# A change to a kernel

A Trainium2 kernel in Tile. Each change is traced through the code before it is run; then its result is given, and at the end why.

## The inputs

From the reference program:

~~~python
D_MODEL = 1024
BATCH = 1
SEQ = 512
DEPTH = 2
DEC_BATCH = 8
DEC_SEQ = 4
PAST_LEN = 2048
PAGE_SIZE = 128
HEAD_DIM = 64
N_MIXERS = 2
N_A_LAYERS = (DEPTH + 1) // 2
N_B_LAYERS = DEPTH // 2
WINDOWS = (128, 512, 2048)
DILATIONS = (1, 4, 16)
N_GROUPS = 3
GROUP_HEADS = 4
A_HEADS = N_GROUPS * GROUP_HEADS
A_KEYS = WINDOWS[0] // DILATIONS[0] + 1
A_QKV = 3 * A_HEADS * HEAD_DIM
A_OUT = GROUP_HEADS * HEAD_DIM
Q_BLOCK = 128
N_MEM = 256
MEM_HEADS = 4
MEM_W = MEM_HEADS * HEAD_DIM
RWKV_W = 3 * D_MODEL // 4
RWKV_HEADS = RWKV_W // HEAD_DIM
LORA_DECAY = 64
LORA_A = 64
C_SHIFT = 3 * RWKV_W + LORA_DECAY + LORA_A
GN_EPS = 64e-5
A_GATE = A_OUT + MEM_W
A_IN = A_QKV + MEM_W + A_GATE
B_GATE = RWKV_W + MEM_W
B_IN = C_SHIFT + MEM_W + B_GATE
N_BUCKETS = 32
MAX_DISTANCE = WINDOWS[-1]
RMS_EPS = 1e-6
NEG_INF = -1e30
SCALE = HEAD_DIM ** -0.5
kernel_name = "hybrid_dilated_rwkv7_memory_decoder_step"
~~~

The reference program's inputs, by name, type and shape:

~~~text
x_prompt: float32 [1, 512, 1024]
x_sample: float32 [8, 4, 1024]
mem_prompt: float32 [1, 256, 1024]
cache_mem_kv: float32 [2, 8, 256, 2, 4, 64]
cache_win0: float32 [1, 8, 128, 2, 4, 64]
cache_win1: float32 [1, 8, 512, 2, 4, 64]
cache_win2: float32 [1, 8, 2048, 2, 4, 64]
state_wkv: float32 [1, 8, 12, 64, 64]
state_shift: float32 [1, 8, 2432]
norm_pre: float32 [2, 1024]
norm_post: float32 [2, 1024]
norm_mem: float32 [2, 1024]
w_mem_kv: float32 [2, 1024, 512]
rel_bias: float32 [32, 12]
w_in_a: float32 [1, 1024, 3072]
w_out_a: float32 [1, 512, 1024]
w_in_b: float32 [1, 1024, 3712]
w_out_b: float32 [1, 1024, 1024]
rwkv_mu: float32 [1, 2432]
rwkv_w0: float32 [1, 768]
rwkv_w_up: float32 [1, 64, 768]
rwkv_a0: float32 [1, 768]
rwkv_a_up: float32 [1, 64, 768]
rwkv_k_k: float32 [1, 768]
rwkv_k_a: float32 [1, 768]
rwkv_r_k: float32 [1, 12, 64]
rwkv_ln_w: float32 [1, 768]
rwkv_ln_b: float32 [1, 768]
~~~

## The kernel

This version passes the check below. Parts that the changes do not touch are left out, as marked.

~~~python
import math
from contextlib import ExitStack
import numpy as np
import concourse.bass as bass
import concourse.bacc as bacc
import concourse.tile as tile
from concourse import mybir
import concourse.bass_utils as bass_utils
from bass_rust import DependencyClass, DependencyInfo, DependencyReason
F32 = mybir.dt.float32
SYNC = DependencyInfo(DependencyClass.Sync, DependencyReason.DATA)
F32R = mybir.dt.float32r
# ... lines 13 to 15 left out
PSUM = bass.MemoryType.PSUM
DRAM = bass.MemoryType.DRAM
TMPB = 6
WLV = (2, 3, 4, 7)
# ... lines 20 to 22 left out
HB = 3
RAWB = 2
RAWO = 3
XRB = 14
OFF = {0.0: 0, 8.0: 0, 9.0: -200, 10.0: -200}
ET = mybir.EngineType
D, A, G = ET.DVE, ET.Activation, ET.Pool
MENG = set(), set(), set()
PROGS = ('wpxwwpxwpxwpxPxwPswPxxsPxPssWwPPWsWPsWss', 'xrxxPIWrPIWxPsrsIWPsrxWaaxPasabxasbaPxbaPPsasbbIsbb', 'brermrArAmABmBBABmABAmBmABmmAmBme')
LOP = (0, 3, 4)
WOB = 10
DU = 2
GEARLY = 7
LAT = [5.27, 4.95, 0.91, 0.04, 5.79, 2.87, 1.13, 1.6, 1.9, 0.42, 3.14]
RANK = [6, 7, 7, 2, 2, 2.5, 4, 8.5]
RHO, DEBT = 0.35, 0.54
LOD = [6, 0]
OZ = 2
SEARLY = [1, 2]
SBANK = 'q'
NEND = 3
RRES = 10.5
KB = 6
# ... lines 46 to 51 stand in the diff
NT = 544
HF = 272
HALF = (slice(0, HF), slice(HF, NT))
PART = (slice(0, 256), slice(256, NT))
SCALE = 0.125
NEG = -1e30
N_BUCKETS, MAX_DISTANCE = 32, 2048
GORD = (1, 2, 0)
def _bucket(dist):
    dist = np.asarray(dist)
    exact = N_BUCKETS // 2
    d = np.maximum(dist, 1).astype(np.float32)
    large = exact + (np.log(d / np.float32(exact)) / np.float32(math.log(MAX_DISTANCE / exact))
                     * np.float32(N_BUCKETS - exact)).astype(np.int32)
    return np.where(dist < exact, dist, np.minimum(large, N_BUCKETS - 1))
def _constants():
    c = {}
    c["ident"] = np.eye(128, dtype=np.float32)
    ohp = np.zeros((33, 9, 256), np.float32)
    for m in range(9):
        for x in range(255):
            n = 127 - x
            if m < 7:
# ... lines 75 to 127 left out
    st, tt = np.arange(64)[:, None], np.arange(64)[None, :]
    c["mk"] = np.tile(np.concatenate([st < tt, st <= tt], 1).astype(np.float32), (2, 1))
    st, tt = np.arange(32)[:, None], np.arange(32)[None, :]
    mk = np.concatenate([st < tt, st <= tt], 1).astype(np.float32)
    same = np.tile(st // 4 == tt // 4, (1, 2))
# ... lines 133 to 141 left out
    c["same"] = np.tile(np.eye(32, dtype=np.float32), (4, 4))
# ... lines 143 to 152 left out
class Stream:
    def __init__(self, rank, gen, dense, ready):
        self.rank, self.gen, self.dense, self.ready = rank, gen, dense, ready
        self.need, self.begun = None, False
class Flow:
    def __init__(self, tc):
        self.tc, self.now, self.debt, self.streams, self.events = tc, 0.0, 0.0, [], {}
    def spawn(self, rank, gen, dense=False):
        self.streams.append(Stream(rank, gen, dense, self.now))
    def done(self, name, delay=0.0):
        self.events[name] = self.now + delay
    def pick(self):
        for s in self.streams:
            if s.need in self.events:
                s.ready, s.need = max(s.ready, self.events[s.need]), None
        can = [s for s in self.streams if s.need is None]
        if any(s.begun for s in can):
            can = [s for s in can if s.begun or not s.dense]
        soon = min(s.ready for s in can)
        self.now = max(self.now, soon)
        ready = [s for s in can if s.ready <= self.now]
        first = min(ready, key=lambda s: s.rank)
        dense = [s for s in ready if s.dense]
# ... lines 176 to 178 left out
    def run(self):
        while self.streams:
            s = self.pick()
            try:
                with self.tc.high_priority(OFF[s.rank]) if OFF.get(s.rank) else ExitStack():
                    r = next(s.gen)
# ... lines 185 to 187 left out
            if r is None or isinstance(r, str):
# ... lines 189 to 191 left out
            s.ready = self.now + r[1]
            s.begun = s.dense
            self.debt = min(max(self.debt + (-r[0] if s.dense else RHO * r[0]), -DEBT), 4 * DEBT)
    def last(self, engine=mybir.EngineType.PE):
        return next(i for i in reversed(self.tc.nc.cur_bb.bb.instructions) if i.engine == engine)
class Ctx:
    pass
def _device(tc, I, O):
    nc = tc.nc
    es = ExitStack()
    def pool(stack, name, bufs=1, space=None, side=None):
        kw = {} if space is None else {"space": space}
        if side is not None:
# ... lines 205 to 210 left out
    pn = pool(es, "norm", 2)
# ... lines 212 to 223 left out
    def ps_zs(name):
        return psum[0].tile([128, 1024], F32, tag="zs", bufs=1, name=name)
    def ps_c(tag, name, bufs=1):
        return psum[0].tile([128, 512], F32, tag=tag, bufs=bufs, name=name)
# ... lines 228 to 241 left out
    def by_turns(token, engine=ET.PE):
        tc.stamp_issue_order_token(next(i for i in reversed(nc.cur_bb.bb.instructions) if i.engine == engine), token)
    def split_piece(src, name, hl=None, lo_eng=nc.gpsimd, raw=None):
        if raw is None:
            raw = pw.tile([128, 512], F32, tag="raw", bufs=RAWB, name=f"raw_{name}")
        if src is not None:
            nc.sync.dma_start(raw, src)
        if hl is None:
# ... lines 250 to 258 left out
    def mm1(ps, hi, lo, xh, xl, n, first, last):
        nc.tensor.matmul(ps[:, :n], hi, xh, start=first, stop=False)
        nc.tensor.matmul(ps[:, :n], lo, xh, start=False, stop=False)
        nc.tensor.matmul(ps[:, :n], hi, xl, start=False, stop=last)
# ... lines 263 to 267 left out
    def add_squares(acc, sq, n, first, last):
        for i in (0, 256, 128) if n > 256 else (0, 128):
            w = min(128, n - i)
            nc.tensor.matmul(acc[0:w, i // 128:i // 128 + 1], sq[:, i:i + w], ones[:, 0:1],
                             start=first and i == 0, stop=last and i == 128)
    def rstd_begin(acc, n, name, eps=1e-6):
        nb = (n + 127) // 128
        rv = pn.tile([128, 2, 3], F32, tag="rv", name=f"rv_{name}")
        nc.vector.memset(rv[:, 0], 1.0)
        for i in range(nb):
            w = min(128, n - 128 * i)
            if w < 128 or i == 0:
                e = i + 1 if w < 128 else n // 128
                nc.vector.tensor_scalar(rv[0:w, 0, i:e], acc[0:w, i:e], 1.0 / 1024, eps, ALU.mult, ALU.add)
        nc.gpsimd.tensor_tensor(rv[:, 1, 0:nb], rv[:, 0, 0:nb], mhalf.to_broadcast([128, nb]), ALU.pow)
        return rv
    def rstd_mid(rv, n, name):
        nb = (n + 127) // 128
        rvx = pn.tile([128, 3, 128], F32, tag="rvx", bufs=1, name=f"rvx_{name}")
        nc.scalar.copy(rvx[:, 0:nb], rv[:, 1, 0:nb, None].to_broadcast([128, nb, 128]))
        return rvx
    def rstd_end(rvx, n, ps, out=None):
# ... lines 290 to 292 left out
        if out is None:
            return ps[:, :n]
        nc.scalar.copy(out, ps[:, :n])
    def rstd_of(acc, n, bank, name, out=None, eps=1e-6):
        return rstd_end(rstd_mid(rstd_begin(acc, n, name, eps), n, name), n, bank(f"rs_{name}"), out)
# ... lines 298 to 302 left out
    def memory_in(l, pm, hl):
        mh, ml = hl[:, 0], hl[:, 1]
        sq = []
        for i in range(2):
            m = pm.tile([128, 4, 256], F32, tag="mraw", bufs=2 - l, name=f"mraw{l}{i}")
            nc.sync.dma_start(m, I["mem"][:, 4 * i:4 * i + 4])
            for k in range(4):
# ... lines 310 to 313 left out
                if l:
                    by_turns("after", A)
                    by_turns("after", D)
                if k % 2:
                    yield
            if l == 0:
                nc.scalar.activation(m, m, AF.Square)
                sq.append(m)
        if l == 0:
# ... lines 323 to 326 left out
            rstd_of(acc, 256, lambda name: ps_c("so", name), "m", rsm)
    def memory_kv(l, mh, ml, pm, kvpool, ws=None, bank=None):
        kT[l] = kvpool.tile([128, 2, 256], F32, name=f"mkT{l}")
        vM[l] = kvpool.tile([128, 2, 256], F32, name=f"mvM{l}")
        for mt in range(4):
# ... lines 332 to 340 left out
            nc.sync.dma_start(O["memkv"][l, mt], dst)
            yield
            if mt >= 2:
                pt = bank[:, (mt - 2) * 256:] if bank is not None else ps_q(f"mvp{l}{mt}")
# ... lines 345 to 377 left out
    def proj(wsrc, name, evac, w=None):
        for _ in proj_steps(wsrc, name, evac, w):
            pass
    nc.sync.dma_start(pv, I["pv"])
    first, second, sums = [], [], []
    with ExitStack() as pro:
# ... lines 384 to 391 left out
        for h in range(2):
            x = xs[h]
            sq = []
            for i in range(2):
                if h == 0:
                    first.append(split_piece(None, f"a18{i}", lo_eng=nc.vector, raw=raws[i]))
                else:
                    second.append(split_piece(None, f"a19{i}", raw=raws[2 + i]))
# ... lines 400 to 404 left out
                sq.append(pm.tile([128, 4, HF], F32, tag="sq", bufs=2, name=f"sq{h}{i}"))
# ... lines 406 to 409 left out
            sums.append(sq[0])
# ... lines 411 to 418 left out
        for h in range(2):
# ... lines 420 to 422 left out
            rv = rstd_begin(acc, HF, f"x0{h}")
            nc.scalar.copy(xx[h], rv[:, 0])
            rstd_end(rstd_mid(rv, HF, f"x0{h}"), HF, ps_s(f"rs_x0{h}"), rs[0][h])
            nc.vector.tensor_tensor(o[:, 2:4, HALF[h]], o[:, 2:4, HALF[h]],
                                    rs[0][h][:, None, :].to_broadcast([128, 2, HF]), ALU.mult)
# ... lines 428 to 430 left out
    def qkv_column(kind, g, f):
# ... lines 432 to 450 left out
        nc.sync.dma_start(O["win"][kind - 1, g, f], t)
# ... lines 452 to 467 left out
    def cross(l, qm, o, o0, get):
        kv = get("kv", f"kv{l}")
        if kv is not None:
# ... lines 471 to 473 left out
        for f in range(2):
            for qb in range(4):
                n = f"x{l}{f}{qb}"
                if l:
                    S = ps_zs(f"S{n}")
# ... lines 479 to 497 left out
                pt = ps_q(f"pt{n}") if l else ps_c("so", f"pt{n}")
                for j in range(4):
                    nc.tensor.transpose(pt[:, j * 128:j * 128 + 128], P[:, j // 2, (j % 2) * 128:(j % 2) * 128 + 128], ident)
                PT = get("xPT", f"PT{n}")
# ... lines 502 to 519 left out
        for bg in range(2):
            n = f"y{l}{bg}"
            S = ps_zs(f"S{n}") if l else ps_s(f"S{n}")
            kx = []
            for i in range(2):
                t = get("cc", f"kx{n}{i}")
                b = bg * 4 + 2 * i
                kx.append(t.rearrange("p (b f r) -> p b f r", b=2, f=2))
# ... lines 528 to 541 left out
            pt = ps_q(f"pt{n}") if l else ps_c("so", f"pt{n}")
            for j in range(2):
                nc.tensor.transpose(pt[:, j * 128:j * 128 + 128], P[:, j * 128:j * 128 + 128], ident)
            PT = get("xPT", f"PT{n}")[:, 0:2]
# ... lines 546 to 549 left out
            for i in range(2):
                t = get("cc", f"vx{n}{i}")
                b = bg * 4 + 2 * i
                vx.append(t.rearrange("p (b k c) -> p b k c", b=2, k=2))
# ... lines 554 to 560 left out
            nc.vector.tensor_tensor(om, po[:, 0:256].rearrange("p (h d) -> p h d", h=4),
                                    hmask[:, :, None].to_broadcast([128, 4, 64]), ALU.mult)
            yield 0.6, 1.0
            pt = ps_q(f"sel{n}") if l else ps_c("so", f"sel{n}")
# ... lines 565 to 569 left out
    with ExitStack() as pb:
        pm = pool(pb, "mem", 1, side="right")
        hl = pm.tile([128, 2, 8, 256], F32R, name="mhl0")
        for _ in memory_in(0, pm, hl):
            pass
        for _ in memory_kv(0, hl[:, 0], hl[:, 1], pm, pk0):
# ... lines 576 to 589 left out
        for _ in cross(0, o[:, 2:4], o, 2, get0):
# ... lines 591 to 647 left out
    def attention(f, pat):
# ... lines 649 to 679 left out
        def sums(c, Ps):
            PT = []
            for hh in range(2):
                P, n = Ps[hh], f"{f}{c}{hh}"
                PT.append(pat.tile([128, 4, 128], F32, tag="PT", bufs=2, name=f"PT{n}"))
# ... lines 685 to 689 left out
            parts = [(g, g + 1, slice(0, 128)) for g in (1, 2)]
# ... lines 691 to 698 left out
        before = None
# ... lines 700 to 747 left out
    def sample_turn(bg):
        P = sP[bg]
        PT = P[:, 0:1152].rearrange("p (j q) -> p j q", q=128)
# ... lines 751 to 759 left out
    def sample_values(bg):
        PT = sP[bg][:, 0:1152].rearrange("p (j q) -> p j q", q=128)
# ... lines 762 to 824 left out
    def bank(h):
        return ps_c("so", "ssz1") if h else ps_o("ssz0")
    acc, rp, rx, wo, wide, xr, ready = [bank(0), bank(1)], [None, None], [None, None], [], [], {}, {}
# ... lines 828 to 832 left out
    def output_piece():
        mt = len(wo)
        if mt < 8:
            src, eng = I["w_out_a"][mt // 2][:, mt % 2 * 512:mt % 2 * 512 + 512], nc.vector if mt in WLV else nc.gpsimd
# ... lines 837 to 852 left out
    half = {}
    def first_half(mt):
        half[mt] = target(0, mt)
# ... lines 856 to 872 left out
        ready[h, mt] = sq
# ... lines 874 to 947 left out
    order = {"p": (first_half(mt) for mt in range(4)), "P": (product(h, mt) for h in range(2) for mt in range(8)), "w": iter(output_piece, 0), "W": iter(memory_piece, 0),
             "I": memory_in(1, po_, memb), "r": rstd1(), "a": begin(0), "b": normal(0), "A": begin(1), "B": normal(1),
             "e": early(), "s": sums(), "x": x_in()}
    for k, prog in enumerate(PROGS):
        with tc.manual_schedule(engines={ET.PE} | MENG[k]) if MENG[k] is not None else ExitStack():
# ... lines 953 to 955 left out
            for c in prog:
                if c != " ":
                    next(order[c])
# ... lines 959 to 961 left out
    begun = ready["b18"]
# ... lines 963 to 966 left out
    p1 = ExitStack()
    otag[0] = "y"
    p1s.append(1)
    psum[0] = pool(p1, "ps1", 1, PSUM)
    rw = pool(p1, "rw", 1)
# ... lines 972 to 976 left out
    zS = rw.tile([128, 2, 128], F32, name="zS")
# ... lines 978 to 997 left out
    nc.vector.tensor_tensor(sh0, sh0, pv[:, PV["mu"], None].to_broadcast([128, 19, 8]), ALU.mult)
# ... lines 999 to 1004 left out
    flow = Flow(tc)
    def column(m, out, part=None):
# ... lines 1007 to 1024 left out
        yield from proj_steps(I["w_in_b"][m], f"b{m}", evac, part and part[0], (1,) if part else (0, 1))
# ... lines 1026 to 1028 left out
    xa = rw.tile([128, 2, 2, NT], F32, tag="AR", bufs=2, name="xa")
    xb = rw.tile([128, 4 * NT], F32, tag="BK", bufs=2, name="xb")
    xp = rw.tile([128, 4, 512], F32, tag="SR", bufs=2, name="xp")
    xc = rw.tile([128, 2, 1024], F32, tag="UV", bufs=2, name="xc")
    turns = Ctx()
    turns.of = {"kv": [xb[:, 0:1024].rearrange("p (t f m) -> p t f m", t=2, f=2)],
# ... lines 1035 to 1040 left out
    def get1(tag, name):
        t = turns.of[tag]
        t.append(t.pop(0))
        return t[-1]
    def cross1():
        yield from cross(1, xa[:, 0], xa[:, 1], 0, get1)
        for f in range(2):
            nc.sync.dma_start(omd[f], xa[:, 1, f])
        flow.done("cross", 3.0)
    hx = {}
    def gate(j):
# ... lines 1052 to 1071 left out
        yield from proj_steps(I["w_in_b"][21 + j if j < 8 else 11 + j], f"b1{j}_", evac)
        if j < 6:
            nc.sync.dma_start(ud[j], uj)
        elif j < 8 and len(hx) == 2:
            flow.done("hx", 1.5)
        yield None
    H2 = (slice(0, 64), slice(64, 128))
    CH = [slice(64 * c, 64 * c + 64) for c in range(8)]
    SM = slice(512, NT)
    def unit(c, j, h):
        a = ((c - j) % 8 // 2 * 2 + h) * 64
        return H2[(c + j) % 2], slice(a, a + 64)
    def turned(c, j, h):
        return h ^ (c + j) % 2
    def score(c, j, h):
        a = ((c - j) % 8 // 2 * 2 + turned(c, j, h)) * 64
        return H2[(c + j) % 2], slice(a, a + 64)
    def block(i, j, e):
        return (2 * i + j, e), ((2 * i + j + 1) % 8, 1 - e)
    PAIRS = ((0, 0), (1, 1), (1, 0), (0, 1))
    both = (nc.vector.tensor_copy, nc.scalar.copy)
    sts, qs = [Ctx() for _ in range(3)], [Ctx() for _ in range(6)]
    def pair(p):
        st = sts[p // 2]
        j = p % 2
        return st, qs[p], j, f"{p}", st.AR[:, j, 0], st.AR[:, j, 1], st.BK[:, j, 0], st.BK[:, j, 1]
    def decay(p):
        g = p // 2
        if p % 2 == 0:
            st = sts[g]
            st.AR = rw.tile([128, 2, 2, NT], F32, tag="AR", bufs=2, name=f"AR{g}")
            st.BK = rw.tile([128, 2, 2, NT], F32, tag="BK", bufs=2, name=f"BK{g}")
            st.DT = rw.tile([128, 2, 16], F32, tag="DT", bufs=2, name=f"DT{g}")
            st.DF = rw.tile([128, 2, 8], F32, tag="DF", bufs=2, name=f"DF{g}")
        st, q, j, n, A_, R_, B_, K_ = pair(p)
        tw, ta = (tmp(f"{x}{n}") for x in ("tw", "ta"))
        q.tw, q.ta, L, Lx = tw, ta, K_, A_
# ... lines 1109 to 1121 left out
        nc.vector.tensor_tensor_scan(L, scanm, tw, 0.0, ALU.mult, ALU.add)
        nc.gpsimd.tensor_tensor(Lx, L, tw, ALU.subtract)
        nc.scalar.activation(R_, L, AF.Exp)
        nc.scalar.activation(A_, Lx, AF.Exp)
        nc.scalar.activation(B_, L, AF.Exp, scale=-1.0)
        nc.gpsimd.tensor_copy(st.DT[:, j, 0:8], R_[:, 63:512:64])
        for h, r in enumerate(H2):
            nc.gpsimd.tensor_copy(st.DF[r, h ^ j], R_[r, 63:512:64])
        nc.gpsimd.tensor_copy(st.DT[:, j, 8:16], R_[:, 515:NT:4])
        flow.done(f"decay{p}", LAT[4])
    def keys(p):
        st, q, j, n, A_, R_, B_, K_ = pair(p)
# ... lines 1134 to 1138 left out
        yield 0.0, LAT[0]
# ... lines 1140 to 1143 left out
        rv = pp.tile([128, 2, 10], F32, tag="rv", bufs=2, name=f"rv{n}")
        nc.vector.memset(rv[:, 0, 8:10], 1.0)
        nc.vector.tensor_scalar(rv[:, 0, 0:8], pss[:, 0:8], 1e-24, None, ALU.max)
        nc.vector.tensor_scalar(rv[0:32, 0, 8:10], pss[0:32, 8:10], 1e-24, None, ALU.max)
        nc.gpsimd.tensor_tensor(rv[:, 1], rv[:, 0], mhalf.to_broadcast([128, 10]), ALU.pow)
        rvx = pp.tile([128, 10, 64], F32, tag="rvx", bufs=1, name=f"rvx{n}")
        nc.scalar.copy(rvx, rv[:, 1, :, None].to_broadcast([128, 10, 64]))
# ... lines 1151 to 1153 left out
        yield 0.5, LAT[1]
# ... lines 1155 to 1166 left out
        flow.done(f"keys{p}", LAT[5])
    def receptance(p):
        st, q, j, n, A_, R_, B_, K_ = pair(p)
# ... lines 1170 to 1173 left out
        flow.done(f"receptance{p}", 2.0)
    def values(p):
        st, q, j, n, A_, R_, B_, K_ = pair(p)
        yield f"receptance{p}"
        bv = rw.tile([128, NT], F32, tag="bv", bufs=6, name=f"bv{n}")
        bvs.append(bv)
        for h in range(2):
            ps = ps_t(f"bo{n}{h}")
            nc.tensor.matmul(ps[:, :HF], bd1, q.xr[:, HALF[h]], start=True, stop=True)
            nc.vector.tensor_tensor(bv[:, HALF[h]], ps[:, :HF], q.xv[:, HALF[h]], ALU.mult)
            yield 0.46, 0
        flow.done(f"values{p}")
    def scores(p):
        g = p // 2
        yield f"keys{p}"
        yield f"values{p}"
        if p % 2 == 0:
            if g:
                yield f"scores{2 * g - 1}"
            st = sts[g]
            st.SA = rw.tile([128, 2, 2, 512], F32, tag="SA", bufs=2, name=f"SA{g}")
            st.SR = rw.tile([128, 2, 2, 512], F32, tag="SR", bufs=2, name=f"SR{g}")
            st.UV = rw.tile([128, 2, 2, 512], F32, tag="UV", bufs=2, name=f"UV{g}")
# ... lines 1197 to 1202 left out
        st, q, j, n, A_, R_, B_, K_ = pair(p)
        AR, BK, SA, SR, UV, DT = st.AR, st.BK, st.SA, st.SR, st.UV, st.DT
        def by_token(src0, src1, dst, dsts, name):
# ... lines 1206 to 1219 left out
            for x, (src, a) in enumerate((src0, src1)):
                for hh, r in enumerate(H2):
# ... lines 1222 to 1225 left out
        for i in (0, 2):
            pts = [ps_t(f"sc{n}{i}{e}") for e in range(2)]
            for k in range(2):
                for x in range(2):
                    a = (2 * k + x) * 128
                    for e in (1, 0):
                        for c, h in block(i + k, j, e)[::1 - 2 * e]:
                            nc.tensor.matmul(pts[e][unit(c, j, h)[0], a:a + 128], BK[H2[h], j, x, CH[c]],
                                             AR[H2[h], j, :, CH[c]], start=True, stop=True)
                            by_turns(f"sc{n}{i}")
            yield 1.0, 0
            for e in range(2):
                pt = pts[e].rearrange("p (i x k t) -> p x i k t", x=2, k=2, t=64)
                for dst, k in ((SA, 0), (SR, 1)):
                    dst = dst.rearrange("p x j (i e t) -> p x j i e t", e=2, t=64)[:, :, j, i:i + 2, e]
                    nc.vector.tensor_tensor(dst, pt[:, :, :, k],
                                            mk[:, None, None, 64 * k:64 * k + 64].to_broadcast([128, 2, 2, 64]), ALU.mult)
            yield 0.0, LAT[10]
        pt = ps_t(f"sc{n}s")
        for x in range(2):
            for hh, r in enumerate(H2):
                o_ = 64 * hh + 32 * x
                nc.tensor.matmul(pt[o_:o_ + 32, 0:64], BK[r, j, x, SM], AR[r, j, :, SM], start=True, stop=True)
# ... lines 1249 to 1251 left out
        flow.done(f"scores{p}", 1.5)
        for x in range(2):
            bs = BK[:, j, x, 0:512].rearrange("p (c t) -> p c t", t=64)
            nc.gpsimd.tensor_tensor(bs, bs, DT[:, j, 0:8, None].to_broadcast([128, 8, 64]), ALU.mult)
        bs = BK[:, j, :, SM].rearrange("p k (b t) -> p k b t", t=4)
        nc.gpsimd.tensor_tensor(bs, bs, DT[:, j, None, 8:16, None].to_broadcast([128, 2, 8, 4]), ALU.mult)
        yield from by_token((AR.rearrange("p j x t -> p (j x t)"), 2 * j * NT), (q.xv, 0), lambda x: UV[:, x, j], st.UVs[:, j], "av")
        flow.done(f"tokens{p}", 1.0)
        flat = BK.rearrange("p j x t -> p (j x t)")
        yield from by_token((flat, 2 * j * NT), (flat, (2 * j + 1) * NT), lambda x: BK[:, j, x, 0:512], st.BKs[:, j], "bk")
        flow.done(f"ready{p}", 1.0)
    Q0, Q1 = [slice(64 * hh, 64 * hh + 32) for hh in range(2)], [slice(64 * hh + 32, 64 * hh + 64) for hh in range(2)]
    def products(g):
        st = sts[g]
        yield f"scores{2 * g + 1}"
        AR, SA, UV = st.AR, st.SA, st.UV
# ... lines 1268 to 1274 left out
        yield f"end{g - 1}" if g else "cross"
        TP = ps_zs(f"T{g}")
# ... lines 1277 to 1281 left out
        for r in Q0:
            nc.gpsimd.tensor_tensor(ts[r, 1], ts[r, 0], ident[r, None, r].to_broadcast([32, 2, 32]), ALU.add)
        yield 0.0, 1.6
        def square(k):
# ... lines 1286 to 1290 left out
            for hh, r in enumerate(Q0):
# ... lines 1292 to 1294 left out
                else:
                    both[hh](ts[r, 2], p)
                    nc.gpsimd.tensor_tensor(SAs[r], SAs[r], ident[r, None, r].to_broadcast([32, 2, 32]), ALU.add)
        for s in range(1, 31):
            w = 31 - s
            pd = flat[:, 0:s * w].rearrange("p (j t) -> p j t", t=w)
            nc.vector.tensor_tensor(pd, TP[:, 0:s, s:s + 1].to_broadcast([128, s, w]),
                                    TT[:, s:s + 1, s + 1:32].to_broadcast([128, s, w]), ALU.mult)
            nc.vector.tensor_tensor(TP[:, 0:s, s + 1:32], TP[:, 0:s, s + 1:32], pd, ALU.add)
            if s in (12, 22):
                yield 0.0, LAT[9]
# ... lines 1306 to 1308 left out
                yield 0.2, LAT[9]
            else:
                yield 0.0, LAT[9]
        nc.vector.transpose(TX.rearrange("p u s -> p s u"), TP)
        yield 0.0, LAT[6]
        pt = ps_q(f"X{g}1")
        for u in range(16):
            for a, b in zip(Q0, Q1):
# ... lines 1317 to 1321 left out
        yield 1.0, LAT[7]
        pt = ps_q(f"X{g}2")
        for u in range(16):
            for a, b in zip(Q0, Q1):
# ... lines 1326 to 1328 left out
        yield 1.0, LAT[7]
        yield f"tokens{2 * g + 1}"
        for e in range(2):
            pt = ps_t(f"w{g}{e}")
            for j in range(2):
                for i in range(4):
                    for c, h in block(i, j, e):
                        a = (4 * j + i) * 64
                        nc.tensor.matmul(pt[H2[h], a:a + 64], UV[unit(c, j, h)[0], 0, j, unit(c, j, h)[1]],
                                         SA[unit(c, j, h)[0], 0, j, score(c, j, h)[1]], start=True, stop=True)
            both[e](AR[:, :, 0, 0:512].rearrange("p j (i e t) -> p j i e t", e=2, t=64)[:, :, :, e],
                    pt.rearrange("p (j i t) -> p j i t", j=2, t=64))
            yield 1.0, 0
        u = st.u = UV[:, 0].rearrange("p j (c e v) -> p (j c) e v", c=4, e=2)
        for k in range(2):
            for i in range(2):
                pt = ps_t(f"{'qv'[k]}{g}{i}")
                for c in range(4 * i, 4 * i + 4):
                    for j, h in PAIRS:
                        r, cs = score(c, j, h)
                        e = turned(c, j, h)
                        a = (c % 4 * 2 + e) * 64
                        nc.tensor.matmul(pt[r, a:a + 64], SA[r, 1 - k, j, cs],
                                         u[r, c, e] if k else UV[r, 1, j, unit(c, j, h)[1]], start=True, stop=True)
                both[i](UV[:, 0, i], pt)
                yield 1.0, 0
        flow.done(f"chain{g}", 1.0)
        if g not in SEARLY:
            flow.spawn(RANK[4], sample(g))
        flow.done(f"products{g}")
    def norm(g, yps, n, name, out):
        st = rw.tile([128, 4, 8], F32, tag="gst", bufs=2, name=f"gst{g}{name}")
        y = rw.tile([128, 8 if n > 1 else 1, 64], F32, tag="yc" if n > 1 else "ycs", bufs=2 if n > 1 else 1, name=f"yc{g}{name}")[:, 0:n]
        y2 = rw.tile([128, 8, 64], F32, tag="zx", bufs=2, name=f"y2{g}{name}")[:, 0:n]
        yps = yps[:, 0:n * 64].rearrange("p (c v) -> p c v", v=64)
        nc.vector.tensor_reduce(st[:, 0, 0:n], yps, AX.X, ALU.add)
        nc.vector.scalar_tensor_tensor(y, st[:, 0, 0:n, None].to_broadcast([128, n, 64]), -1.0 / 64, yps,
                                       ALU.mult, ALU.add)
        nc.scalar.activation(y2, y, AF.Square)
        yield 0.0, NLAT[0]
        nc.vector.tensor_reduce(st[:, 1, 0:n], y2, AX.X, ALU.add)
        nc.vector.tensor_scalar(st[:, 2, 0:n], st[:, 1, 0:n], 1.0 / 64, 64e-5, ALU.mult, ALU.add)
        nc.gpsimd.tensor_tensor(st[:, 3, 0:n], st[:, 2, 0:n], mhalf.to_broadcast([128, n]), ALU.pow)
        yield 0.0, NLAT[1]
        nc.vector.tensor_tensor(y, y, st[:, 3, 0:n, None].to_broadcast([128, n, 64]), ALU.mult)
        yield 0.0, LAT[8]
        pt = ps_q(f"gn{g}{name}")
        if n > 1:
            for c in range(0, n, 2):
                two = pt[:, c * 64:c * 64 + 128].rearrange("p (k t) -> p k t", k=2)
                nc.tensor.transpose(two[:, ::-1] if c % 4 else two, y[:, c:c + 2].rearrange("p h v -> p (h v)"), ident)
        else:
            for r in H2:
                nc.tensor.matmul(pt[r, 0:64], y[r, 0], ident[r, r], start=True, stop=True)
        out(pt)
        yield 0.06 * n, 0
        flow.done(f"norm{g}{name}", 1.0)
    def norm_later(parts):
        next(parts)
        flow.spawn(RANK[6], parts)
# ... lines 1389 to 1392 left out
    def sample(g):
        st = sts[g]
        AR, DT, BKs, UVs, SAs, SRs = st.AR, st.DT, st.BKs, st.UVs, st.SAs, st.SRs
        yield f"tokens{2 * g + 1}"
        yield 0.0, 1.0
        for k in range(2):
            pt = ps_q(f"{'qw'[k]}{g}s")
            for j in range(2):
                for hh, r in enumerate(H2):
# ... lines 1402 to 1405 left out
            if k:
                nc.vector.tensor_copy(AR[:, :, 0, SM], pt[:, 0:64].rearrange("p (j t) -> p j t", j=2))
# ... lines 1408 to 1413 left out
        for j in range(2):
            p = 2 * g + j
            S0.append(rw.tile([128, 8, 64], F32, tag="S0", bufs=2, name=f"S0s{p}"))
            nc.sync.dma_start(S0[j], I["wkv"][p])
            pz = ps_c(SBANK, f"zs{p}")
            zv = pz[:, 0:64].rearrange("p (x b t) -> p x b t", x=2, t=4)
            for b in range(8):
                for r in H2:
                    nc.tensor.matmul(zv[r, :, b], S0[j][r, b], AR[r, j, :, 512 + 4 * b:516 + 4 * b], start=True, stop=True)
            zf.append(rw.tile([128, 64], F32, tag="zr", bufs=2, name=f"zf{p}"))
            nc.scalar.copy(zf[j], pz[:, 0:64])
            nc.gpsimd.tensor_tensor(S0[j], S0[j], DT[:, j, 8:16, None].to_broadcast([128, 8, 64]), ALU.mult)
            yield 0.6, 1.0
        pu = ps_c(SBANK, f"us{g}")
        for j in range(2):
            for k in range(2):
                for hh, r in enumerate(H2):
                    cs = slice(64 * j, 64 * j + 64)
                    if k == 0:
                        nc.tensor.matmul(pu[Q0[hh], cs], SAs[Q0[hh], j], uq[Q0[hh], j], start=j == 0, stop=False)
                    else:
                        nc.tensor.matmul(pu[Q0[hh], cs], zf[j][r, 0:32], ident[r, r], start=False, stop=j == 1)
# ... lines 1436 to 1438 left out
        for j in range(2):
            p = 2 * g + j
            UX = rw.tile([128, 8, 64], F32, tag="zx", bufs=2, name=f"UX{p}")
            nc.gpsimd.tensor_tensor(UX, UVs[:, j, None, :].to_broadcast([128, 8, 64]),
                                    smask[:, :, None].to_broadcast([128, 8, 64]), ALU.mult)
            yield 0.0, 3.0
            pst = ps_c(SBANK, f"sts{p}")
            for r in H2:
                nc.tensor.matmul(pst[r, :], BKs[r, j], UX[r].rearrange("p b v -> p (b v)"), start=True, stop=True)
            nc.vector.tensor_tensor(S0[j], pst.rearrange("p (b v) -> p b v", b=8), S0[j], ALU.add)
            nc.sync.dma_start(O["wkv_s"][p], S0[j])
            yield 0.9, 0
        yps = ps_c(SBANK, f"ys{g}")
        for k in range(2):
            for q in QO:
                hh, j = q // 2, q % 2
                r, rq = H2[hh], slice(32 * q, 32 * q + 32)
                if k == 0:
                    nc.tensor.matmul(yps[rq, 0:64], SRs[r, j], UVs[r, j], start=True, stop=False)
                else:
                    nc.tensor.matmul(yps[rq, 0:64], zf[j][r, 32:64], ident[r, r], start=False, stop=True)
        def out(pt):
            for j in range(2):
                add_affine(2 * g + j, pt[:, 32 * j:32 * j + 32], SM, False)
# ... lines 1463 to 1489 stand in the diff
                for j, h in PAIRS:
# ... lines 1491 to 1542 stand in the diff
        t = tmp("lora")
        yield from column(18, t, begun)
        nc.scalar.activation(t[0:64], t[0:64], AF.Tanh)
        for k in range(2):
            nc.scalar.copy(lora[k][H2[k]], t[H2[k]])
            nc.vector.tensor_tensor(lora[k][H2[1 - k]], t[H2[k]], lora[k][H2[k]].bitcast(F32), ALU.subtract)
        flow.done("lora", 3.0)
        for j in (8, 9):
            yield from gate(j)
        flow.spawn(RANK[5], cross1())
        for p in range(6):
            g = p // 2
            q = qs[p]
            if p == 2:
                yield "cross"
            if p == 4:
                yield "end0"
                yield "sample0"
            flow.spawn(RANK[0], decay(p))
            q.xk = col(f"xk{p}")
            yield from column(6 + p, q.xk)
            flow.spawn(RANK[1], keys(p))
            q.xr = col(f"xr{p}")
            yield from column(p, q.xr)
            flow.spawn(RANK[1], receptance(p))
            q.xv = col(f"xv{p}")
            yield from column(12 + p, q.xv)
            flow.spawn(RANK[1], values(p) if p < 5 else values5())
            flow.spawn(RANK[2], scores(p))
            if p % 2:
                flow.spawn(RANK[3], products(g))
                flow.spawn(0, recur(g))
        flow.done("columns")
    def values5():
        yield from values(5)
        flow.done("values5")
    def gates():
        yield "cross"
        yield "lora"
        for n, j in enumerate(GORDER):
# ... lines 1583 to 1586 left out
            yield from gate(j)
        flow.done("gates", 3.0)
    us, ends = {}, []
    out = Ctx()
    TOK = [slice(128 * t, 128 * t + 128) for t in range(4)]
    def gated(j, ts):
        if j not in us:
            us[j] = rw.tile([128, NT], F32, tag="u", bufs=2, name=f"ug{j}")
            nc.sync.dma_start(us[j], ud[j])
        uj = us[j][:, ts]
        nc.vector.scalar_tensor_tensor(uj, bvs[j][:, ts], vec("lnb", j), uj, ALU.add, ALU.mult)
        if ts.stop == NT:
            nc.scalar.copy(xsm[:, j], us[j][:, SM])
        nc.scalar.copy(out.h1[:, 0, j, ts], uj)
        (nc.vector if j in LOD else nc.gpsimd).tensor_tensor(out.h1[:, 1, j, ts], uj, out.h1[:, 0, j, ts].bitcast(F32), ALU.subtract)
    def by_token(t, hs, ws, name):
        ps = ps_mm(f"{name}{t}")
        for i, ((xh, xl), (wh, wl)) in enumerate(zip(hs, ws)):
# ... lines 1605 to 1608 left out
    def of_sample(ks, ws, name):
        ps = ps_mm(f"{name}s")
        for i, (k, w) in enumerate(zip(ks, ws)):
# ... lines 1612 to 1616 left out
    def piece(k, half, hl=None):
        return split_piece(I["w_out_b"][2 * k + half], f"o{k}{half}", hl)
    def crossed():
# ... lines 1620 to 1622 left out
        for half in range(2):
            ws = [piece(k, half) for k in (6, 7)]
            for t in range(4):
                if len(z) == 4 * half + t:
                    yield "end1"
                    out.ar = rw.tile([128, 2176], F32, tag="AR", bufs=2, name="last")
                    z.append(out.ar[:, 0:512])
                ps = by_token(t, (hx[6], hx[7]), ws, f"o0{half}")
                (nc.scalar.copy if t % 2 or half < OZ else nc.vector.tensor_copy)(z[4 * half + t], ps)
                yield 1.35, 0
            nc.scalar.copy(zS[:, half], of_sample((6, 7), ws, f"o0{half}"))
            yield 0.8, 0
            yield None
        flow.done("crossed")
        flow.spawn(RRES, residuals(), True)
    def residuals():
        yield "end1"
        out.p1 = [tmp(f"post1{half}")[:, 0:512] for half in range(2)]
        for half in range(2):
            nc.sync.dma_start(out.p1[half], I["post1"][None, 512 * half:512 * half + 512].to_broadcast([128, 512]))
        out.xS, out.pS = out.ar[:, 512:768], out.ar[:, 768:1024]
        out.same = out.ar[:, 1792:1920]
        nc.sync.dma_start(out.same, I["same"])
        for q in range(4):
            nc.sync.dma_start(out.pS[32 * q:32 * q + 32].rearrange("p (h f) -> p h f", h=2),
                              I["post1"][None].rearrange("o (h q f) -> o h q f", h=2, q=4)[:, :, q].to_broadcast([32, 2, 128]))
        x = [rw.tile([128, 2176 if tag == "BK" else 2048], F32, tag=tag, bufs=2, name=f"x1{tag}") for tag in ("BK", "SA")]
        out.x = [x[half][:, 512 * t:512 * t + 512] for half in range(2) for t in range(4)]
        for t in range(4):
            for half in range(2):
                nc.sync.dma_start(out.x[4 * half + t].rearrange("p (k t) -> p k t", k=4), x1d[:, 4 * half:4 * half + 4, TOK[t]])
        nc.sync.dma_start(out.xS.rearrange("p (k t) -> p k t", k=8), x1d[:, :, SM])
        yield 0.0, 3.0
        for t in range(4):
            for half in range(2):
                x, pt = out.x[4 * half + t], ps_mm(f"x1{t}{half}")
                for k in range(4):
                    nc.tensor.transpose(pt[:, 128 * k:128 * k + 128], x[:, 128 * k:128 * k + 128], ident)
                nc.scalar.copy(x, pt)
                yield 0.55, 0
        pt = ps_mm("x1s")
        for k in range(8):
            q = 32 * (k % 4)
            nc.tensor.matmul(pt[q:q + 32, 128 * (k // 4):128 * (k // 4) + 128], out.xS[:, 32 * k:32 * k + 32], ident, start=True, stop=True)
# ... lines 1667 to 1683 stand in the diff
        for half in range(2):
# ... lines 1685 to 1720 stand in the diff
        yield "crossed"
        out.w2h = rw.tile([128, 4, 512], F32R, tag="UV", bufs=2, name="w2h")
        out.w2l = rw.tile([128, 4, 512], F32R, tag="SR", bufs=2, name="w2l")
        for g in range(2):
            for e in (f"norm{g}_8", f"norm{g}s"):
                yield e
            ks = (2 * g, 2 * g + 1)
            for k in ks:
                gated(k, slice(0, NT))
            hs = [(out.h1[:, 0, k], out.h1[:, 1, k]) for k in ks]
            for half in range(2):
                ws = [piece(k, half) for k in ks]
                for t in range(4):
                    if t == 1:
                        piece(4 + g, half, (out.w2h[:, 2 * g + half], out.w2l[:, 2 * g + half]))
                    ps = by_token(t, hs, ws, f"o1{g}{half}")
                    nc.vector.tensor_tensor(out.z[4 * half + t], out.z[4 * half + t], ps, ALU.add)
                    yield 1.35, 0
                nc.vector.tensor_tensor(zS[:, half], zS[:, half], of_sample(ks, ws, f"o1{g}{half}"), ALU.add)
# ... lines 1740 to 1764 stand in the diff
    flow.spawn(10, outer(), True)
    flow.run()
    nc.sync.dma_start(O["shift"], shout)
    pr.close()
    p1.close()
    es.close()
_OUT = {
    "memkv": (2, 4, 128, 256),
    "win": (2, 3, 2, 128, 4, 136),
    "y": (NT, 1024),
    "wkv_p": (3, 128, 2, 64),
    "wkv_s": (6, 128, 8, 64),
    "shift": (128, 19, 9),
}
def _feat(v):
    return v.reshape(-1, 128).T
def _wtiles(w):
    K, M = w.shape
    return w.reshape(K // 128, 128, M // 128, 128).transpose(2, 1, 0, 3).reshape(M // 128, 128, K)
def kernel(**inputs):
    a = {k: np.asarray(v) for k, v in inputs.items()}
    I = dict(_CONST)
    xs = np.concatenate([a["x_prompt"][0], a["x_sample"].reshape(32, 1024)], 0)
# ... lines 1788 to 1827 left out
    G = {n: np.asarray(r[f"out_{n}"]) for n in _OUT}
    global DBG
    DBG = G
    mk = G["memkv"].reshape(2, 512, 256).transpose(0, 2, 1).reshape(2, 1, 256, 2, 4, 64)
    win = G["win"].reshape(2, 3, 256, 4, 136)
    win0 = G["win"][:, 0].reshape(2, 256, 136, 4).transpose(0, 1, 3, 2)
# ... lines 1834 to 1836 left out
    y = G["y"]
    kp = G["wkv_p"].reshape(3, 2, 64, 2, 64)
    kp = np.stack([kp[:, 0], kp[:, 1, :, ::-1]], 1).transpose(0, 3, 1, 4, 2).reshape(1, 1, 12, 64, 64)
    ks = G["wkv_s"].reshape(6, 2, 64, 8, 64).transpose(3, 0, 1, 4, 2).reshape(1, 8, 12, 64, 64)
    sh = G["shift"].transpose(2, 1, 0).reshape(9, 2432)
# ... lines 1842 to 1844 left out
~~~

## The check

Each version is built for the chip and then run in the instruction-level simulator with its race detector on. The run must end, and the outputs must be finite and agree with the reference within bounds. A version can fail by a data race, a semaphore race, a deadlock, NaN or inf, wrong values, a read of memory that it has not written, or a refusal by the build. The simulator fills memory that was never written with NaN and refuses most reads of bytes that still belong to an earlier tile. Tile gives a tile its slot at its first write; tiles of one tag take their slots in the order in which the code first writes them, while other ready work may be reordered; a deadlock over slots is found when the kernel is built.

## Change 1, to the kernel above

~~~diff
--- before.py
+++ after.py
@@ -46,6 +46,8 @@
 NLAT = [0.8, 1.04]
 CCB = 9
 PB_ = 4
+CSTART = 1
+CLOSE = 'C Y L C L C Y L C C L Y C C Y C N0 C N0 Y C N0 N0 N0 N0 C O0 Y C O0 N1 N1 C O1 N1 N1 N1 N1 Y Y N2 O1 N2 O2 C C N2 O2 N2 O0 O0 O0 O0 O0 N2 N2 O3 O3 O1 O1 O1 O1 O1 O2 O2 O2 O2 O2 O3 O3 O3 O3 O3'
 YB = [[[0, 4], [4, 8]], [[0, 4], [4, 8]], [[0, 4], [4, 6], [6, 8]]]
 QUARTERS = (1, 1), (0, 0), (1, 0), (0, 1)
 QO = (0, 2, 1, 3)
@@ -1463,27 +1465,25 @@
         norm_later(norm(g, yps, 1, "s", out))
         yield 0.5, 0
         flow.done(f"sample{g}")
-    def recur(g):
-        st = sts[g]
-        yield f"ready{2 * g + 1}"
-        yield f"chain{g}"
-        yield f"end{g - 1}" if g else "cross"
-        AR, BK, SR, UV, DF, u = st.AR, st.BK, st.SR, st.UV, st.DF, st.u
-        St = rw.tile([128, 2, 64], F32, tag="St", bufs=4, name=f"St{g}i")
-        nc.vector.memset(St, 0.0)
-        zs = ps_zs(f"z{g}").rearrange("p (e k c v) -> p e k c v", k=2, c=4, v=64)
-        yps = None
-        states, last = [], None
-        def put(out, lhs, rhs, start, stop):
+    class Chunks:
+        def __init__(self, g):
+            self.g, self.st = g, sts[g]
+            self.states, self.last, self.c, self.yps, self.norms = [], None, 0, None, []
+            self.St = rw.tile([128, 2, 64], F32, tag="St", bufs=4, name=f"St{g}i")
+            nc.vector.memset(self.St, 0.0)
+            self.states.append(self.St)
+            self.zs = ps_zs(f"z{g}").rearrange("p (e k c v) -> p e k c v", k=2, c=4, v=64)
+        def put(self, out, lhs, rhs, start, stop):
             nc.tensor.matmul(out, lhs, rhs, start=start, stop=stop)
-            if last:
-                tc.add_manual_dep(flow.last(), last.name, SYNC, reason="one half of a bank")
-            tc.stamp_issue_order_token(flow.last(), f"chain{g}")
-        def y_of(cs, e):
-            nonlocal yps
+            if self.last:
+                tc.add_manual_dep(flow.last(), self.last.name, SYNC, reason="one half of a bank")
+            tc.stamp_issue_order_token(flow.last(), f"chain{self.g}")
+        def y_of(self, cs, e):
+            g, (AR, SR, UV, u) = self.g, (self.st.AR, self.st.SR, self.st.UV, self.st.u)
             a, b = [ab for ab in YB[g] if ab[0] <= cs[0] < ab[1]][0]
             if cs[0] == a and e:
-                yps = ps_c("y", f"y{g}_{a}")
+                self.yps = ps_c("y", f"y{g}_{a}")
+            yps = self.yps
             steps = [(c, k, t) for c in cs for k in range(3) for t in range(2) if (c or k) and (k == 0 and t) == e]
             for step in steps:
                 c, k, t = step
@@ -1491,52 +1491,80 @@
                     if turned(c, j, h) == t:
                         r, s = score(c, j, h)
                         lhs = SR[r, 2 - k, j, s] if k else AR[H2[h], j, 1, CH[c]]
-                        rhs = (UV[r, 1, j, unit(c, j, h)[1]] if k == 1 else u[r, c, t] if k else states[c][H2[h], j ^ h])
+                        rhs = (UV[r, 1, j, unit(c, j, h)[1]] if k == 1 else u[r, c, t] if k else self.states[c][H2[h], j ^ h])
                         y = ((c - a) * 2 + h) * 64
-                        put(yps[r, y:y + 64], lhs, rhs, e and step == steps[0], not e and step == steps[-1])
+                        self.put(yps[r, y:y + 64], lhs, rhs, e and step == steps[0], not e and step == steps[-1])
             c = cs[1]
-            if e:
-                return
-            if c == b - 1:
+            if not e and c == b - 1:
                 def out(pt):
                     pt = pt[:, 0:(b - a) * 128].rearrange("p (c j t) -> p c j t", j=2, t=64)
                     for j in range(2):
                         add_affine(2 * g + j, pt[:, :, j], slice(64 * a, 64 * b), True)
-                norm_later(norm(g, yps, 2 * (b - a), f"_{b}", out))
-        for c in range(8):
-            n = f"{g}_{c}"
-            states.append(St)
-            if c:
-                for j, h in PAIRS:
-                    r, cs = score(c, j, h)
-                    put(zs[r, turned(c, j, h), 0, c % 2], AR[H2[h], j, 0, cs], St[H2[h], j ^ h], True, True)
-                nc.vector.tensor_tensor(u[:, c], zs[:, :, 0, c % 2], u[:, c], ALU.add)
-                Sd = rw.tile([128, 2, 64], F32, tag="Sd", bufs=2, name=f"Sd{n}")
-                nc.gpsimd.tensor_tensor(Sd, St, DF[:, :, c:c + 1].to_broadcast([128, 2, 64]), ALU.mult)
-                yield 0.25, 0
-                if c % 2:
-                    y_of((c - 1, c), True)
-                    yield 0.2, LAT[2]
-                else:
-                    y_of((c - 2, c - 1), False)
-                    yield 1.1, 0
+                self.norms.append(norm(g, yps, 2 * (b - a), f"_{b}", out))
+        def inputs(self):
+            g, c, St = self.g, self.c, self.St
+            for j, h in PAIRS:
+                r, cs = score(c, j, h)
+                self.put(self.zs[r, turned(c, j, h), 0, c % 2], self.st.AR[H2[h], j, 0, cs], St[H2[h], j ^ h], True, True)
+            nc.vector.tensor_tensor(self.st.u[:, c], self.zs[:, :, 0, c % 2], self.st.u[:, c], ALU.add)
+            self.Sd = rw.tile([128, 2, 64], F32, tag="Sd", bufs=2, name=f"Sd{g}_{c}")
+            nc.gpsimd.tensor_tensor(self.Sd, St, self.st.DF[:, :, c:c + 1].to_broadcast([128, 2, 64]), ALU.mult)
+        def state(self):
+            c, st, zs = self.c, self.st, self.zs
             for k in (1, 0):
                 for j, h in PAIRS:
                     r, cs = unit(c, j, h)
                     e = turned(c, j, h)
-                    put(zs[H2[h], e, 1, c % 2], BK[r, j, k, cs], UV[r, 1, j, cs] if k else u[r, c, e], k == 1, k == 0)
-            Sn = rw.tile([128, 2, 64], F32, tag="St", bufs=4, name=f"St{n}")
+                    self.put(zs[H2[h], e, 1, c % 2], st.BK[r, j, k, cs], st.UV[r, 1, j, cs] if k else st.u[r, c, e], k == 1, k == 0)
+            Sn = rw.tile([128, 2, 64], F32, tag="St", bufs=4, name=f"St{self.g}_{c}")
             sn = zs[:, ::-1, 1, c % 2] if c % 2 else zs[:, :, 1, c % 2]
             if c:
-                nc.vector.tensor_tensor(Sn, sn, Sd, ALU.add)
+                nc.vector.tensor_tensor(Sn, sn, self.Sd, ALU.add)
             else:
                 nc.vector.tensor_copy(Sn, sn)
-            step = flow.last(mybir.EngineType.DVE)
+            self.step = flow.last(ET.DVE)
+            self.St = Sn
+            self.states.append(Sn)
+            self.c += 1
+        def parts(self):
+            while self.c < 8:
+                if self.c:
+                    self.inputs()
+                    yield
+                self.state()
+                yield
+            nc.sync.dma_start(O["wkv_p"][self.g], self.St)
+            yield
+    def recur(g):
+        yield f"ready{2 * g + 1}"
+        yield f"chain{g}"
+        yield f"end{g - 1}" if g else "cross"
+        C = Chunks(g)
+        def ended():
+            for n in C.norms:
+                norm_later(n)
+            C.norms.clear()
+        for c in range(8):
+            if g == 2 and c == CSTART:
+                flow.done("closing")
+                out.chunks = C
+                return
+            if c:
+                C.inputs()
+                yield 0.25, 0
+                if c % 2:
+                    C.y_of((c - 1, c), True)
+                    yield 0.2, LAT[2]
+                else:
+                    C.y_of((c - 2, c - 1), False)
+                    ended()
+                    yield 1.1, 0
+            C.state()
             yield 0.5, LAT[3]
-            St = Sn
-        last = step
-        y_of((6, 7), False)
-        nc.sync.dma_start(O["wkv_p"][g], St)
+        C.last = C.step
+        C.y_of((6, 7), False)
+        ended()
+        nc.sync.dma_start(O["wkv_p"][g], C.St)
         yield 0.75, 0
         flow.done(f"end{g}")
     def dense():
@@ -1667,17 +1695,6 @@
         nc.scalar.copy(out.xS, pt[:, 0:256])
         yield 0.55, 0
         flow.done("residuals")
-    def scaled(z, rv, post, x, eng, fixed):
-        for a, p in zip(z, post):
-            eng.tensor_tensor(a, a, p, ALU.mult)
-            if fixed and eng is nc.vector:
-                turn()
-        yield
-        for a, b in zip(z, x):
-            nc.vector.scalar_tensor_tensor(a, a, rv[:, 1, 0:1], b, ALU.mult, ALU.add)
-            if fixed:
-                turn()
-        yield
     def last(t):
         rv = out.ar[:, 1920 + 8 * t:1926 + 8 * t].rearrange("p (k i) -> p k i", k=2)
         z = [out.z[4 * half + t] for half in range(2)]
@@ -1685,36 +1702,36 @@
             ps = by_token(t, [(out.h1[:, 0, k], out.h1[:, 1, k]) for k in (4, 5)],
                           [(out.w2h[:, 2 * k + half], out.w2l[:, 2 * k + half]) for k in range(2)], f"o2{half}")
             nc.vector.tensor_tensor(z[half], z[half], ps, ALU.add)
-            if t == 3:
-                turn()
             nc.scalar.activation(out.ar[:, 1024:1536], z[half], AF.Square, scale=1.0 / 32, accum_out=rv[:, 0, half:half + 1])
-            yield 1.35, 0
+            yield
         nc.vector.scalar_tensor_tensor(rv[:, 0, 2:3], rv[:, 0, 0:1], 4e-6, rv[:, 0, 1:2], ALU.add, ALU.add)
         nc.gpsimd.tensor_tensor(rv[:, 1, 0:1], rv[:, 0, 2:3], mhalf, ALU.pow)
-        ends.append(end(t, z, rv))
-        next(ends[-1])
-    def turn(engine=D, token="last"):
-        tc.stamp_issue_order_token(flow.last(engine), token)
-    def end(t, z, rv):
-        yield from scaled(z, rv, out.p1, [out.x[4 * half + t] for half in range(2)], nc.vector if t == 3 else nc.gpsimd, True)
+        yield
+        eng = nc.vector if t == 3 else nc.gpsimd
         for half in range(2):
+            eng.tensor_tensor(z[half], z[half], out.p1[half], ALU.mult)
+            yield
+        for half in range(2):
+            nc.vector.scalar_tensor_tensor(z[half], z[half], rv[:, 1, 0:1], out.x[4 * half + t], ALU.mult, ALU.add)
             nc.sync.dma_start(O["y"][TOK[t], 512 * half:512 * half + 512], z[half])
-        yield
+            yield
     def last_sample():
         rv = pn.tile([128, 2, 3], F32, tag="rv", name="rvls")
         for half in range(2):
             ps = of_sample((4, 5), [(out.w2h[:, 2 * k + half], out.w2l[:, 2 * k + half]) for k in range(2)], f"o2{half}")
             nc.vector.tensor_tensor(zS[:, half], zS[:, half], ps, ALU.add)
-            yield 0.8, 0
+            yield
         nc.scalar.activation(out.ar[:, 1536:1792], zS.rearrange("p h f -> p (h f)"), AF.Square, scale=1.0 / 32, accum_out=rv[:, 0, 0:1])
         pt = ps_mm("sss")
         nc.tensor.matmul(pt[:, 0:1], out.same, rv[:, 0, 0:1], start=True, stop=True)
         nc.vector.tensor_scalar(rv[:, 0, 2:3], pt[:, 0:1], 4e-6, None, ALU.add)
         nc.gpsimd.tensor_tensor(rv[:, 1, 0:1], rv[:, 0, 2:3], mhalf, ALU.pow)
-        list(scaled([zS.rearrange("p h f -> p (h f)")], rv, [out.pS], [out.xS], nc.gpsimd, False))
+        zs = zS.rearrange("p h f -> p (h f)")
+        nc.gpsimd.tensor_tensor(zs, zs, out.pS, ALU.mult)
+        nc.vector.scalar_tensor_tensor(zs, zs, rv[:, 1, 0:1], out.xS, ALU.mult, ALU.add)
         for q in range(4):
             nc.sync.dma_start(O["y"][SM].rearrange("t (h q f) -> t h q f", h=2, q=4)[:, :, q], zS[32 * q:32 * q + 32])
-        yield 0.2, 0
+        yield
     def outer():
         yield "gates"
         out.h1 = pxg.tile([128, 2, 8, NT], F32R, tag="xg", name="h1")
@@ -1740,25 +1757,34 @@
                 yield 0.8, 0
         yield "residuals"
         yield "norm2s"
-        for j in (4, 5):
-            gated(j, SM)
-        yield 0.0, 2.0
-        yield from last_sample()
-        for a, b in YB[2]:
-            yield f"norm2_{b}"
+        yield "closing"
+        closing()
+        yield 0.0, 0
+    def closing():
+        C = out.chunks
+        def y_parts():
+            for c in range(1, 9):
+                yield C.y_of((c - 1, c) if c % 2 else (c - 2, c - 1), c % 2 == 1)
+        def block(a, b, norm):
+            for _ in norm:
+                yield
             for j in (4, 5):
                 gated(j, slice(64 * a, 64 * b))
-                if b == 8:
-                    turn()
-            if b == 8:
-                for e in ends[:NEND]:
-                    list(e)
-            yield 0.0, 2.0
-            for t in range(a // 2, b // 2):
-                yield from last(t)
-        for e in ends[:NEND - 1:-1]:
-            list(e)
-            yield 0.2, 0
+                yield
+        def of_samples():
+            for j in (4, 5):
+                gated(j, SM)
+            yield
+            yield from last_sample()
+        parts = {"C": C.parts(), "Y": y_parts(), "L": of_samples()}
+        for t in range(4):
+            parts[f"O{t}"] = last(t)
+        with tc.manual_schedule(engines={ET.PE, D, A, G}):
+            for s in CLOSE.split():
+                if s[0] == "N" and s not in parts:
+                    parts[s] = block(*YB[2][int(s[1])], C.norms[int(s[1])])
+                next(parts[s])
+        assert all(next(p, None) is None for p in parts.values())
     flow.spawn(8, dense(), True)
     flow.spawn(RANK[7], gates(), True)
     flow.spawn(9.5, crossed(), True)
~~~

### Trace

1. The hunks in order.
   - Constants: adds `CSTART = 1` and the token string `CLOSE`.
   - `recur` becomes the class `Chunks` plus a thin `recur`. It touches tag "St" (4 slots), tag "Sd" (2), the two-bank `zs`, the one-slot bank "y", and `u`, `states`, `last`.
   - `y_of` now appends norms to a list instead of spawning them.
   - `recur(2)` stops at chunk 1 and hands `C` over through `out.chunks`.
   - `scaled`, `turn` and `end` go. `last(t)` and `last_sample` absorb their arithmetic.
   - `outer` waits for "closing", then `closing()` emits everything for group 2 under `manual_schedule(engines={ET.PE, D, A, G})`.

2. Do the token counts exhaust the generators, as the assert demands?
   - `parts()` starts at c=1, since `state()` for c=0 ran in `recur`. It gives 7 inputs, 7 states and 1 dma, so 15. `CLOSE` holds 15 C.
   - `y_parts` yields 8 times, and there are 8 Y.
   - `of_samples` yields 1+2+1 = 4, and there are 4 L.
   - `norm` yields four times and `block` adds two, so 6 each. N0, N1 and N2 stand 6 times each.
   - `last(t)` yields 2+1+2+2 = 7, and each O stands 2+5 times.

   No StopIteration arises and the assert holds.

3. Is each state present when Y reads it? Numbering the Cs: C1 inputs(1), C2 state(1), C3 inputs(2), ..., C13 inputs(7), C14 state(7), C15 the dma. `states[0]` is set in `__init__`, and `state()` of c appends `states[c+1]`, which is the old indexing.
   - First trip: Y1 = `y_of((0, 1), True)` after C1 reads `states[1]`, present.
   - Middle: Y5 = (4,5) True after C9 reads `states[4]` and `states[5]`; state(4) is C8.
   - Last: Y7 = (6,7) True reads `states[6]` and `states[7]`; state(6) is C12. Y8 = (6,7) False needs `u[:, 7]`, written in C13.

   All written before read.

4. Can a slot order deadlock?
   - "St" has 4 slots, so `states[8]` at C14 takes the slot of `states[4]`. Its last reader is Y6, before C12. `states[6]` at C10 needs `states[2]`, last read in Y4, earlier.
   - Bank "y": Y5's first write needs `y2_0` released. Its last readers, `tensor_reduce` and `scalar_tensor_tensor` on `yps`, are in the first N0, ahead of Y5. `y2_6` at Y7 needs the first N1, also ahead. `y2_0` itself follows group 1's norm, since `outer` waits for "norm1_8".
   - "gst", "yc" and "zx" rotate two deep and the norms run one after another.

   No cycle appears.

5. Are the output blocks ready? O0 and O1 read tokens 0–255, gated by the sixth N0, before the first O0. O2 reads 256–383 after the sixth N1. O3 comes after the sixth N2. L gates `SM` before `last_sample` uses it, and "norm2s" is awaited. The old `scaled` products reappear with the same operands, and GpSimd only touches SBUF. The names hold too: `block` is local to `closing`, and `out` in `recur` is the outer `Ctx`. "end2" is no longer signalled, and no printed line waits for it.

6. What of the removed ordering? The old tail ran `last = step` before `y_of((6, 7), False)`, and `put` then tied each matmul by `tc.add_manual_dep(flow.last(), last.name, SYNC, reason="one half of a bank")`. The new `recur` keeps `C.last = C.step`, but group 2 returns at `c == CSTART` first. `closing` never sets it, so `self.last` stays None. What did it guard? `y_of` splits its steps by `t`.
   - For k=0, lhs is `AR[H2[h], ...]` and the output is `yps[r]`. With t=1, `turned` = h ^ (c+j)%2 = 1, so the lhs half is the opposite of r: row tile 64 writes partitions 0–63, and row tile 0 writes 64–127.
   - Every step of the False call has the lhs half equal to the output half: `SR[r]` for k=1 and 2, and `AR[H2[h]]` with H2[h]=r for k=0.

   So True and False calls write the same bank and quadrants from different row tiles.

7. Do the earlier pairs stay apart? Between Y1 and Y2 come C2 and C3. inputs(2) reads the new `St`, which VectorE writes only after state(1)'s matmuls finish. By the Trainium skill's TensorE page, matmuls complete in program order, so Y1 has completed before Y2 issues. Y2 to Y3 has C4 and C5, Y3 to Y4 has C6 and C7, and Y5 to Y6 has C10 and C11. Each contains such a round trip.

8. The last pair: `CLOSE` reads `... C O1 N1 N1 N1 N1 Y Y N2 ...`. Y7 and Y8 are adjacent, with no C between them and no other PE instruction.
   - Y7 ends with c=7. `PAIRS` gives (0,0), turned 1, then (1,1), turned 1^0 = 1. For the latter r = H2[0] and lhs = `AR[64:128]`, so row tile 64 writes partitions 0–63 of bank "y".
   - Y8 begins with c=6, k=0, t=0. Pair (0,0) has turned 0, r = H2[0] and lhs `AR[0:64]`, so row tile 0 writes partitions 0–63 of the same bank.

   Does Y8's first matmul wait on anything newer than Y7? Its rhs is `states[6]`, which Y7 already used, and its lhs `AR` is old. `u[:, 7]` was made in C13, before Y7. No wait arises.

9. Could queue order suffice? The Trainium skill's PSUM page says two TensorE writes from different row tiles into one bank and quadrant at the same time raise the collision, and that software must order them. The TensorE page has matmuls on different row groups starting about 4 ns apart, so they overlap. Tile gives two TensorE instructions queue order only, which is not enough across row tiles. `stamp_issue_order_token` and the manual schedule, as far as the printed lines show, fix issue order and not completion. The suspicion follows through to an unordered pair.

10. Is the same defect elsewhere? `zs` carries `turned` as its bank index in both `inputs` and `state`, so each bank keeps one row-to-column mapping. The `gn` transposes, the `by_token` of `last` and the `sss` matmul use the whole array's rows. Groups 0 and 1 still set `C.last`. Only Y7/Y8 of group 2 is exposed.

11. Weighing: counts, slots, states and readiness close. The one open fault is that group 2 lost the synchronising dependency while `Y Y` stand adjacent on PE. The values could still come out right in the simulator's sequential PE, but the race detector should report a PSUM bank conflict between the True and False halves of `y2_6`. It holds on every schedule, because the PE order is fixed by hand. The forecast is a data race. The remaining doubt is whether the manual schedule adds completion waits that are not printed.

Verdict before the run: it fails with a data race (chance of passing: 13 in 100).

### Result

The version failed with a data race.

~~~text
PsumBankConflict: PSUM bank conflict (core 0): PE WRITE(y2_6_10161) and the earlier PE WRITE(y2_6_10161) both use PSUM bank 7, partitions 0-31, and nothing orders them: the earlier instruction is PE instruction #5948 and engine PE is only synchronized with PE instructions through #5942. PSUM collision: two Tensor Engine matmuls from different row tiles (stationary operands at SBUF partitions 64 and 0, tiling mode 64x64) write the same PSUM bank quadrant (partitions 0-63 and 0-63) without ordering. The PE array runs different row tiles of one tiling mode concurrently; on trn2 this is NRT error 1004 (PSUM_COLLISION) at 4 or more fp32 columns per matmul and silently wrong sums at 1-2 columns.
Prior Instruction I-10165 :  PE Matmult out=[dt.float32@y2_6_10161_set+192:[[512, 64], [1, 64]]] in=[dt.float32@St2_6_10113_set+8192:[[128, 64], [1, 64]], dt.float32@AR2_6983_set+141344:[[2176, 64], [1, 64]]] start_tensor_calc=False stop_tensor_calc=False tile_size=(64, 64) tile_position=(64, 0) 
Current Instruction I-10166 :  PE Matmult out=[dt.float32@y2_6_10161_set:[[512, 64], [1, 64]]] in=[dt.float32@St2_5_10053_set:[[128, 64], [1, 64]], dt.float32@AR2_6983_set+928:[[2176, 64], [1, 64]]] start_tensor_calc=False stop_tensor_calc=False tile_size=(64, 64) tile_position=(0, 0) 
~~~

## Trying a fix

Step 8 found this: the prior I-10165 is Y7's last matmul (`St2_6`, row tile 64), the current I-10166 is Y8's first (`St2_5`, row tile 0), both on `y2_6`, partitions 0-63. The repair restores the wait on `C.step`, with state(7) between them.

~~~diff
--- before.py
+++ after.py
@@ -48,5 +48,5 @@
 PB_ = 4
 CSTART = 1
-CLOSE = 'C Y L C L C Y L C C L Y C C Y C N0 C N0 Y C N0 N0 N0 N0 C O0 Y C O0 N1 N1 C O1 N1 N1 N1 N1 Y Y N2 O1 N2 O2 C C N2 O2 N2 O0 O0 O0 O0 O0 N2 N2 O3 O3 O1 O1 O1 O1 O1 O2 O2 O2 O2 O2 O3 O3 O3 O3 O3'
+CLOSE = 'C Y L C L C Y L C C L Y C C Y C N0 C N0 Y C N0 N0 N0 N0 C O0 Y C O0 N1 N1 C O1 N1 N1 N1 N1 Y C Y N2 O1 N2 O2 C N2 O2 N2 O0 O0 O0 O0 O0 N2 N2 O3 O3 O1 O1 O1 O1 O1 O2 O2 O2 O2 O2 O3 O3 O3 O3 O3'
 YB = [[[0, 4], [4, 8]], [[0, 4], [4, 8]], [[0, 4], [4, 6], [6, 8]]]
 QUARTERS = (1, 1), (0, 0), (1, 0), (0, 1)
@@ -1765,4 +1765,6 @@
         def y_parts():
             for c in range(1, 9):
+                if c == 8:
+                    C.last = C.step
                 yield C.y_of((c - 1, c) if c % 2 else (c - 2, c - 1), c % 2 == 1)
         def block(a, b, norm):
~~~

State(7)'s matmuls now follow Y7 on PE, its VectorE step waits for them, and each Y8 matmul waits for that step, so Y7 is complete. `CLOSE` still has 15 C and 8 Y. `states[8]` takes the slot of `states[4]`, last read in Y6, and the hand order gains no cycle. The remaining risk is a second fault that the conflict hid in the output blocks after Y8; the traced readiness makes that unlikely. Chance of passing: 88 in 100.

The patched version passed the check.

The run confirms that no unordered pair is left that the check reports; the patched version was not run on a chip. The patch cures the fault with the order that groups 0 and 1 keep. It gives up the adjacent `Y Y`: state(7) moves ahead of `N2 O1 N2 O2`, and Y8 waits for its VectorE step. The two edits were tested only together. The earlier pairs still rely on the `C` tokens between them.

## Why change 1 failed

The deciding rule comes from the Trainium skill's PSUM page: matmuls from different row tiles may not write one bank quadrant at once, and software must order them. Queue order does not.

Before the change, `last = step` stood after the loop. `put` then tied each matmul of `y_of((6, 7), False)` to the VectorE write of the last state, which waits for the state matmuls issued after the True call.

A chip is harmed: at 64 columns, page and message give error 1004.

The trace in hindsight. Step 6 found the lost `last = step` dependency, step 8 named exactly the reported pair, and step 9 supplied the rule. The counts in step 2 recount correctly, and the patched version keeps them: 15 C, 8 Y, 4 L, 6 per N, 7 per O.

Step 10's words on `by_token` rest on left-out lines. Step 11's doubt is settled: the manual schedule added no completion wait for this pair. Step 7's round trips for the earlier pairs hold in the code, and the patched version passed with those pairs unchanged.

To carry over. When a loop's tail moves to a hand-written order, check that each manual dependency is still set on the new path. Then check every pair of matmuls from different row tiles of one tiling mode into one PSUM bank quadrant, adjacent or not, for a completion wait or an explicit drain between them, since PE issue order is neither.
